# One step of a hybrid state-space, feed-forward and mixture-of-experts network

A Trainium2 kernel in raw Bass, and a series of changes to it. Each change is traced through the code, then its result is given.

The kernel runs one block with an instruction queue per engine, ordered by named counting semaphores. Dense weight tiles land in `raw_w`. The scalar queue's `split_1` and a `split_2` on Pool or the vector queue turn each tile into a high and a low part in one of three `part` slots, and the tensor queue forms three products from them. After a convolution loop, a loop over `IT` steps computes the state-space mixing while Pool streams states in and out. Grouped norms, an output projection, an FFN loop, a spatial gating stage and a run-time loop over expert items follow. PSUM banks are handed back and forth by counts such as `proj`, `o_mm`, `m_mm` and `m_free`.

## The inputs

The reference program's inputs, by name, type and shape:

~~~text
x_prompt: float32 [1, 256, 1024]
x_sample: float32 [8, 1, 1024]
state_ssm: float32 [1, 8, 32, 64, 128]
state_conv: float32 [1, 8, 3, 3072]
norm_mix: float32 [2, 1024]
norm_ffn: float32 [2, 1024]
norm_final: float32 [1024]
ssd_w_in: float32 [1, 1024, 5152]
ssd_conv_w: float32 [1, 4, 3072]
ssd_conv_b: float32 [1, 3072]
ssd_dt_bias: float32 [1, 32]
ssd_a_log: float32 [1, 32]
ssd_d: float32 [1, 32]
ssd_gnorm: float32 [1, 2048]
ssd_w_out: float32 [1, 2048, 1024]
sgu_w_in: float32 [1, 1024, 4096]
sgu_b_in: float32 [1, 4096]
sgu_ln_g: float32 [1, 2048]
sgu_ln_b: float32 [1, 2048]
sgu_w_s: float32 [1, 8, 128, 128]
sgu_b_s: float32 [1, 8, 128]
sgu_w_out: float32 [1, 2048, 1024]
ffn_w_gu: float32 [1, 1024, 5632]
ffn_w_down: float32 [1, 2816, 1024]
moe_w_router: float32 [1, 1024, 8]
moe_w_gu: float32 [1, 8, 1024, 7168]
moe_w_down: float32 [1, 8, 3584, 1024]
~~~

## The kernel

This version passes the check below. Parts that the changes do not touch are left out, as marked.

~~~python
from contextlib import ExitStack
import concourse.bass as bass
from concourse import mybir
F32 = mybir.dt.float32
F32R = mybir.dt.float32r
I32 = mybir.dt.int32
ALU = mybir.AluOpType
ACT = mybir.ActivationFunctionType
AX = mybir.AxisListType.X
P = 128
D = 1024
DT = D // P
NP_ = 256
NS = 8
T = NP_ + NS
ROWS = [P, P, NS]
DI = 2048
IT = DI // P
H = 32
G = 4
CD = 3072
CT = CD // P
FF = 2816
FT = FF // P
E = 8
FE = 3584
ET = FE // P
CAP = 128
CHUNKS = -(-T // CAP)
MORE = E * (CHUNKS - 1)
ITEMS = E + MORE + 1
SLOT = 2048
RAW = 8
RING = 7
SSD_RING = 2
PARTS = 3
ETILES = 42
SB = 3
EPS = 1e-5
FAR = 10000.0
class Order:
    def __init__(self, eng, sem):
        self.eng, self.sem, self.n, self.base = eng, sem, 0, 0
    def did(self, ins):
        ins.then_inc(self.sem, 1)
        self.n += 1
    def settle(self, but=0):
        self.eng.wait_ge(self.sem, self.base + (self.n - but))
def hybrid_step(nc, i, o):
    ctx = ExitStack()
    with ctx:
        sems = {}
        def S(name):
            if name not in sems:
                sems[name] = ctx.enter_context(nc.semaphore(name))
            return sems[name]
        def sb(name, shape, dt=F32):
            return ctx.enter_context(nc.sbuf_tensor(name, shape, dt))
# ... lines 59 to 67 left out
        V = sb("V", [P, 240])
# ... lines 69 to 71 left out
        psum = [ctx.enter_context(nc.psum_tensor(f"bank{b}", [P, 512], F32)) for b in range(8)]
        BASE = nc.sbuf_base
        A_AT, AHL_AT, ARENA_AT = BASE, BASE + 8448, BASE + 8448 + 16896
        END = nc.sbuf_usable_end
        slot7 = raw_w[:, 7, :]
        def at(name, shape, offset, dt=F32):
            n = 4
            for k in shape[1:]:
                n *= k
            assert offset + n <= END, (name, offset + n, END)
            return nc.alloc_sbuf_tensor_at(name, shape, dt, offset=offset)
# ... lines 83 to 85 left out
        ARENA = (END - ARENA_AT) // 4
# ... lines 87 to 89 left out
            def __init__(self, ap, size, at=0):
                self.ap, self.size, self.at = ap, size, at
            def take(self, n):
                self.at += n
                assert self.at <= self.size, (self.at, self.size)
                return self.ap[:, self.at - n:self.at]
        NM = [0, 8]
        NF = [16, 24]
        NFIN, GN, CB_, LG, LB = 32, 40, 56, 80, 96
        CW, BI = 112, 208
        NORM = [NM[0], NF[0], NM[1], NF[1], NFIN]
# ... lines 101 to 137 left out
        LAT = r.take(256)[0:H, :]
# ... lines 139 to 187 left out
        GT = r2.take(T)
        Sm = r2.take(3 * CAP).rearrange("p (n c) -> p n c", n=3)
        SG = r2.take(3 * CAP).rearrange("p (n c) -> p n c", n=3)
# ... lines 191 to 200 left out
        Q = r.take(3 * (E + MORE)).rearrange("p (n s) -> p n s", n=3)
        gw2 = r.take(3 * MORE).rearrange("p (n s) -> p n s", n=3)
        OJ = r.take((MORE + 1) * MORE).rearrange("p (j s) -> p j s", s=MORE)
        OX = r.take((MORE + 1) * MORE).rearrange("p (j s) -> p j s", s=MORE)
# ... lines 205 to 210 left out
        def cols(w, kt, c0, width):
            return w.rearrange("(k p) n -> p k n", p=P)[:, :, c0:c0 + width], kt, width
        XO = [16, 17, 18, 19, 20, 21, 22, 23] + list(range(16))
# ... lines 214 to 217 left out
        SSD_TILES = len(dense)
# ... lines 219 to 235 left out
        ND = len(dense)
# ... lines 237 to 240 left out
        def read(n):
            for first, count, name, made, base in (
                    (0, 20, "proj", lambda k: 2 * k + 2, 0), (20, 8, "o_mm", lambda k: k + 1, 0),
                    (28, 22, "ffn", lambda k: k + 1, 0), (50, 16, "o_mm", lambda k: k // 2 + 1, DT),
                    (66, 16, "sgu", lambda k: 2 * k + 2, 0), (82, 8, "o_mm", lambda k: k + 1, 2 * DT)):
                if n < first + count:
                    return S(name), base + made(n - first)
        def split_1(act, n):
            q, landed_ = place[n][:2] if n < ND else eslot[n - ND]
            size = dense[n][1] * dense[n][2] if n < ND else SLOT
            act.wait_ge(S(f"w{q}"), landed_)
            if n >= PARTS:
                act.wait_ge(*read(n - PARTS))
            act.activation(part[:, n % PARTS, 0, 0:size], raw_w[:, q, 0:size], ACT.Copy).then_inc(S("part1"), 1)
        def split_2(eng, n):
            q = place[n][0] if n < ND else eslot[n - ND][0]
            size = dense[n][1] * dense[n][2] if n < ND else SLOT
            eng.wait_ge(S("part1"), n + 1)
            eng.tensor_tensor(part[:, n % PARTS, 1, 0:size], raw_w[:, q, 0:size],
                              part[:, n % PARTS, 0, 0:size].bitcast(F32), ALU.subtract
                              ).then_inc(S("part2_pool" if n < SSD_TILES else "part2"), 1)
        def split_done(n):
            return (S("part2_pool"), n + 1) if n < SSD_TILES else (S("part2"), n - SSD_TILES + 1)
        gu = i["moe_w_gu"][0]
        dn = i["moe_w_down"][0]
        ED = ND - SSD_TILES
        HTR = [0, 10, 11, 12, 13, 14, 17]
        SP, GA, USES = 1, 15, 18
        block = ctx.enter_context(nc.Block())
        nk = range(DT)
        def bcast(ap, shape):
            return ap.to_broadcast(shape)
        def col1(k):
            return ident[0:H, k:k + 1].to_broadcast((H, P))
# ... lines 275 to 325 left out
        def _(pool):
# ... lines 327 to 340 left out
            for w in range(2):
                pool.dma_start(dcol[64 * w:64 * w + 64, :], sd[:, w, :].to_broadcast((64, IT)), allow_slow_non_contiguous=True).then_inc(S("cols_in"), 16)
            pool.dma_start(w00, i["sgu_w_s"][:, :, 0, 0].to_broadcast((P, 8)), allow_slow_non_contiguous=True).then_inc(S("cols_in"), 16)
            pool.dma_start(b00, i["sgu_b_s"][:, :, 0].to_broadcast((P, 8)), allow_slow_non_contiguous=True).then_inc(S("cols_in"), 16)
            pool.dma_start(o[5][0, :, 0:2, :], i["state_conv"][0, :, 1:3, :]).then_inc(S("conv_out"), 16)
            h_in = i["state_ssm"][0].rearrange("b (t w) q n -> t (w q) b n", w=2)
            h_out = o[4][0].rearrange("b (t w) q n -> t (w q) b n", w=2)
            def state_in(t):
                pool.dma_start(st[:, t % SB], h_in[t]).then_inc(S(f"st{t % SB}"), 16)
            def weighted(g):
                pool.wait_ge(S("wend_ready"), 1)
                pool.wait_ge(S("xdt_ready"), 4 * g + 4)
                if g:
                    pool.wait_ge(S("misc"), 4 + 6 * (g - 1) + 2)
                for k, c in ((0, 0), (1, 0), (2, 1)):
                    pool.tensor_tensor(
                        xsf[:, k, :].rearrange("p (h q) -> p h q", q=64),
                        Xdt[:, c, 512 * g:512 * g + 512].rearrange("p (h q) -> p h q", q=64),
                        wend[:, k, 8 * g:8 * g + 8].unsqueeze(2).to_broadcast((P, 8, 64)),
                        ALU.mult).then_inc(S("weighted"), 1)
            def start_states():
                pool.wait_ge(S("start_over"), 1)
                for t in range(SB - 1):
                    state_in(t)
            for n in range(14):
                split_2(pool, n)
                if n == 2:
                    start_states()
            weighted(0)
            for t in range(IT):
                if t % 2 == 0:
                    split_2(pool, 14 + t // 2)
                if t % 4 == 0 and t // 4 + 1 < G:
                    weighted(t // 4 + 1)
                pool.wait_ge(S("y_sample"), t + 1)
                pool.dma_start(h_out[t], st[:, t % SB]).then_inc(S(f"so{t % SB}"), 16)
                if t + SB - 1 < IT:
                    if t >= 1:
# ... lines 379 to 388 left out
            pool.wait_ge(S("conv_out"), 48)
            pool.wait_ge(S("fin_out"), 16 * G)
            pool.wait_ge(S("v_out"), 16)
        @block.scalar
        def _(act):
# ... lines 394 to 407 left out
            def norm(n, before_, ahead=lambda m: None):
                for m in range(DT):
                    ahead(m)
                    act.wait_ge(S("x_ready"), DT * n + m + 1)
                    if m >= 2 or n > 0:
                        act.wait_ge(S("sq_used"), DT * n + before_ + m - 1)
                    act.activation(sq[:, m % 2, :], xT[:, m, :], ACT.Square).then_inc(S("sq_ready"), 1)
                act.wait_ge(S("ms_ready"), n + 1)
                act.activation(rs[:, 1, :], rs[:, 0, :], ACT.Sqrt).then_inc(S("root_ready"), 1)
                if n < 3:
                    for m in nk:
                        act.wait_ge(S("a_ready"), DT * n + m + 1)
                        act.activation(ah[:, m, :], aT[:, m, :], ACT.Copy).then_inc(S("a1"), 1)
# ... lines 421 to 425 left out
            for n in range(CT):
# ... lines 427 to 434 left out
                act.activation(raw[:, n % 2, 3:259], psum[n % 2][:, 0:NP_], ACT.Copy).then_inc(S("raw_ready"), 1)
                act.activation(convS[:, XO[n], :, 3], psum[n % 2][:, NP_:T], ACT.Copy).then_inc(S("raw_ready"), 1)
                if n == 4:
                    act.wait_ge(S("dt_abs"), 1)
# ... lines 439 to 450 left out
                if n == 10:
                    for c in range(2):
                        act.wait_ge(S("misc"), c + 1)
                        act.activation(Btok[:, c, :], psum[5 + c][:, :], ACT.Copy).then_inc(S("misc_free"), 1)
                if n == 11:
                    for c in range(2):
                        act.wait_ge(S("misc"), c + 3)
                        act.activation(bcs[:, 512 * c:512 * c + 512], psum[5 + c][0:NS, :], ACT.Copy).then_inc(S("misc_free"), 1)
            act.wait_ge(S("conv_done"), CT)
            act.activation(xbc[:, 15, :], xbc[:, 15, :], ACT.Silu, bias=V[:, CB_ + 15:CB_ + 16]).then_inc(S("xbc_ready"), 1)
            fin_out = o[2][0, 0].rearrange("(g t w) q n -> g (w q) t n", g=G, w=2)
            misc = 4
            for t in range(IT + 1):
                if t < IT and t % 2 == 0:
                    split_1(act, 14 + t // 2)
                if t < IT:
                    act.wait_ge(S("proj"), CT + t + 1)
                    act.activation(zT[:, t, :], psum[(CT + t) % 2][:, 0:T], ACT.Copy).then_inc(S("z_ready"), 1)
                    if t % 4 == 0:
                        g = t // 4
                        act.wait_ge(S("misc"), misc + 1)
                        act.activation(hp, psum[5 + misc % 2][:, :], ACT.Copy).then_inc(S("misc_free"), 1)
                        misc += 1
                        act.wait_ge(S("misc"), misc + 1)
                        if g:
                            act.wait_ge(S("fin_out"), 16 * g)
                        act.activation(fin, psum[5 + misc % 2][:, :], ACT.Copy).then_inc(S("misc_free"), 1)
                        misc += 1
                        act.wait_ge(S("misc_free"), misc)
                        act.dma_start(fin_out[g], fin.rearrange("p (t n) -> p t n", t=4)).then_inc(S("fin_out"), 16)
                        if g:
                            act.wait_ge(S("y_sample"), t)
                        for w in range(2):
                            for half in range(2):
                                act.wait_ge(S("misc"), misc + 1)
                                act.activation(sbc[:, w, 4 * half:4 * half + 4, :],
                                               psum[5 + misc % 2][:, :].rearrange("p (b n) -> p b n", b=4),
                                               ACT.Copy).then_inc(S("misc_free"), 1)
                                misc += 1
                    act.wait_ge(S("seg_ready"), t + 1)
                    if t:
                        act.wait_ge(S("ce_ready"), t)
                    act.activation(el, psum[2 + t % 2][:, :].rearrange("p (h c i) -> p h c i", h=2, c=2)[:, :, 1, :],
                                   ACT.Exp).then_inc(S("el_ready"), 1)
                    if t:
                        act.wait_ge(S("m_ready"), t)
# ... lines 497 to 507 left out
            for g in range(G):
                act.activation(zT[:, 4 * g:4 * g + 4, :], zT[:, 4 * g:4 * g + 4, :], ACT.Silu).then_inc(S("gate_ready"), 1)
            for g in range(G):
                for k in range(4):
                    n = 4 * g + k
                    act.wait_ge(S("gated"), n + 1)
                    act.wait_ge(S("sq_used"), DT + n - 1)
                    act.activation(sq[:, n % 2, :], zT[:, n, :], ACT.Square).then_inc(S("sq_ready"), 1)
                act.wait_ge(S("gms_ready"), g + 1)
                act.activation(rs[:, 1, :], rs[:, 0, :], ACT.Sqrt).then_inc(S("groot_ready"), 1)
                for k in range(4):
                    n = 4 * g + k
                    act.wait_ge(S("yg_ready"), n + 1)
                    act.activation(zh[:, n, :], zT[:, n, :], ACT.Copy).then_inc(S("yg1"), 1)
            norm(1, IT, lambda m: split_1(act, 22 + m) if m else None)
            act.dma_start(wsr, i["sgu_w_s"][0].rearrange("g i j -> i g j")).then_inc(S("ws_in"), 16)
            act.dma_start(bsr, i["sgu_b_s"][0]).then_inc(S("bs_in"), 16)
            act.wait_ge(S("fin_out"), 16 * G)
            for n in range(FT + 1):
                if n < FT:
                    split_1(act, SSD_TILES + n + 2)
                    act.wait_ge(S("ffn"), n + 1)
                    if n >= 2:
                        act.wait_ge(S("ffn_h"), n - 1)
                    act.activation(fs[:, n % 2, :], psum[2 * (n % 2)][:, 0:T], ACT.Silu).then_inc(S("ffn_silu"), 1)
                if n:
                    act.wait_ge(S("ffn_h"), n)
                    act.activation(hh[:, n - 1, :], hf[:, (n - 1) % 2, :], ACT.Copy).then_inc(S("ffn_h1"), 1)
            D0 = SSD_TILES + FT
            def ahead_down(m):
                split_1(act, D0 + 2 * m + 2)
                split_1(act, D0 + 2 * m + 3)
# ... lines 540 to 571 left out
            with act.Fori(0, n_items) as item:
                def first_part(use, out):
                    act.wait_ge(S("m_mm"), item * USES + (2 + use + 1))
                    act.activation(out.rearrange("p m c -> p (m c)"), psum[6 + use % 2][:, :], ACT.Copy).then_inc(S("m1"), 1)
# ... lines 576 to 595 left out
                for half in range(2):
                    act.activation(yt[:, 512 * half:512 * half + 512], psum[4 + half][:, :], ACT.Copy).then_inc(S("e_y"), 1)
            norm(4, 2 * IT)
        @block.tensor
        def _(pe):
# ... lines 601 to 603 left out
            tr(psum[5][:, 0:112], vrow[0:112, 0, :], ident[0:112, 0:112])
            tr(psum[5][:, 112:240], vrow[:, 1, :], ident[:, :]).then_inc(S("vec_tr"), 1)
            pe.wait_ge(S("x_in"), 32)
            for m in nk:
# ... lines 608 to 614 left out
            pe.wait_ge(S("vec_ready"), 1)
            for half in range(2):
                for t in range(12):
                    ins = tr(psum[5 + half][:, 24 * t:24 * t + 24], crow[:, P * (12 * half + t):P * (12 * half + t) + P],
                             ident[0:24, 0:24])
                ins.then_inc(S("crow_tr"), 1)
            def sum_square(n, before_, m):
                pe.wait_ge(S("sq_ready"), DT * n + before_ + m + 1)
                mm(psum[7][:, 0:T], ones[:, :], sq[:, m % 2, :], start=(m == 0), stop=(m == DT - 1)).then_inc(S("sq_used"), 1)
            def weight(n):
                _, kt, width = dense[n]
                pe.wait_ge(*split_done(n))
                return [part[:, n % PARTS, u, 0:kt * width].rearrange("p (k n) -> p k n", k=kt) for u in range(2)]
            def product(out, w, x, start, stop):
                mm(out, w[0], x[0], start=start, stop=False)
                mm(out, w[1], x[0], start=False, stop=False)
                return mm(out, w[0], x[1], start=False, stop=stop)
            def dense_tile(bank, w, c, x, start=True, stop=True, k0=0, ready=lambda k: None):
                kt = w[0].shape[1]
                for k in range(kt):
                    ready(k)
                    ins = product(psum[bank][:, 0:T], [u[:, k, c:c + P] for u in w], [u[:, k0 + k, :] for u in x],
                                  start and k == 0, stop and k == kt - 1)
                return ins
            a12 = (ah, al)
            for m in nk:
                sum_square(0, 0, m)
            pe.wait_ge(S("wdt_in"), 16)
            pe.wait_ge(S("convS_ready"), 2)
            for k in nk:
                pe.wait_ge(S("a_ready"), k + 1)
                ins = mm(psum[6][0:H, 0:T], wdt[:, k, :], aT[:, k, :], start=(k == 0), stop=(k == DT - 1))
            ins.then_inc(S("dt_mm"), 1)
            def xtr(q):
                pe.wait_ge(S("xbc_ready"), 8 + q + 1)
                if q >= 2:
                    pe.wait_ge(S("xdt_ready"), q - 1)
                for c in range(2):
                    ins = tr(psum[2 + q % 2][:, P * c:P * c + P], xbc[:, q, P * c:P * c + P], ident[:, :])
                ins.then_inc(S("xtr"), 1)
            for n in range(CT):
# ... lines 656 to 669 left out
                if n == 9:
                    pe.wait_ge(S("spread_ready"), 1)
                    mm(psum[6][:, 256:512], halves, dspr, start=True, stop=True).then_inc(S("sexp_mm"), 1)
                if n == 10:
                    pe.wait_ge(S("xbc_ready"), 8)
# ... lines 675 to 691 left out
                        ins.then_inc(S("misc"), 1)
                    pe.wait_ge(S("cbm_ready"), 2)
                if n >= 12:
                    xtr(n - 12)
            for q in range(12, IT):
                xtr(q)
            misc = 4
            for t in range(IT + 1):
                if t < IT:
                    n = CT + t
                    if t % 2 == 0:
                        w = weight(n // 2)
                    if t >= 2:
                        pe.wait_ge(S("z_ready"), t - 1)
                    if t == 0:
                        pe.wait_ge(S("raw_ready"), 2 * CT)
                    dense_tile(n % 2, w, P * (n % 2), a12).then_inc(S("proj"), 1)
                if t:
                    u = t - 1
                    pe.wait_ge(S("m_ready"), u + 1)
                    pe.wait_ge(S("ce_ready"), u + 1)
                    if u >= 1:
                        pe.wait_ge(S("y_done"), u)
                    if u % 4 == 0:
# ... lines 716 to 724 left out
                if t < IT:
                    if t % 4 == 0:
# ... lines 727 to 729 left out
                        pe.wait_ge(S("misc_free"), misc - 1)
                        mm(psum[5 + misc % 2][:, :], Btok[:, 0, gs], xsf[:, 0, :], start=True, stop=True).then_inc(S("misc"), 1)
                        misc += 1
                        pe.wait_ge(S("misc_free"), misc - 1)
# ... lines 734 to 742 left out
                                for b in range(4):
                                    ins = mm(psum[5 + misc % 2][:, P * b:P * b + P],
                                             ident[0:NS, 4 * half + b:4 * half + b + 1].to_broadcast((NS, P)),
                                             bcs[:, 512 * w_ + P * g:512 * w_ + P * g + P], start=True, stop=True)
                                ins.then_inc(S("misc"), 1)
                                misc += 1
                    if t >= 2:
                        pe.wait_ge(S("seg_ready"), t - 1)
                        pe.wait_ge(S("el_ready"), t - 1)
                    if t == 0:
                        pe.wait_ge(S("xdt_ready"), IT)
                    for h in range(2):
                        ins = mm(psum[2 + t % 2][:, 256 * h:256 * h + 256], col1(2 * t + h), LAT, start=True, stop=True)
                    ins.then_inc(S("la"), 1)
            pe.wait_ge(S("tail_ready"), 1)
            for q in range(6):
                pe.wait_ge(S("misc_free"), misc - (1 if q else 0))
                for k in range(4):
                    ins = tr(psum[5 + misc % 2][0:11, P * k:P * k + P], tail[:, 4 * q + k, :], ident[:, :])
                ins.then_inc(S("misc"), 1)
                misc += 1
            for g in range(G):
                if g:
                    pe.wait_ge(S("gms_ready"), g)
                for k in range(4):
                    pe.wait_ge(S("sq_ready"), DT + 4 * g + k + 1)
                    mm(psum[7][:, 0:T], ones[:, :], sq[:, k % 2, :], start=(k == 0), stop=(k == 3)).then_inc(S("sq_used"), 1)
            def out_proj(n0, per, x, ready, n, before_):
                xbase = DT * n
                for m in nk:
                    if m >= 2:
                        pe.wait_ge(S("x_ready"), xbase + m - 1)
                    for c in range(per):
                        w = weight(n0 + per * m + c)
                        kt = w[0].shape[1]
                        ins = dense_tile(m % 2, w, 0, x, start=(c == 0), stop=(c == per - 1), k0=kt * c,
                                         ready=lambda k: pe.wait_ge(S(ready), kt * c + k + 1) if m == 0 else None)
                    ins.then_inc(S("o_mm"), 1)
                    if m:
                        sum_square(n, before_, m - 1)
                sum_square(n, before_, DT - 1)
            pe.wait_ge(S("z_ready"), IT)
            out_proj(20, 1, (zh, zl), "yg2", 1, IT)
            n0 = SSD_TILES
            pe.wait_ge(S("a2"), 2 * DT)
            for p in range(FT):
                w = weight(n0 + p)
                if p >= 2:
                    pe.wait_ge(S("ffn_h"), p - 1)
                for u in range(2):
                    ins = dense_tile(2 * (p % 2) + u, w, P * u, a12)
                ins.then_inc(S("ffn"), 1)
            pe.wait_ge(S("ffn_h"), FT - 1)
            out_proj(n0 + FT, 2, (hh, hl), "ffn_h2", 2, IT)
            n0 += FT + 16
            pe.wait_ge(S("ws_in"), 16)
            for half in range(2):
                for g in range(4):
                    ins = tr(psum[4 + half][:, P * g:P * g + P], wsr[:, 4 * half + g, :], ident[:, :])
                ins.then_inc(S("ws_tr"), 1)
            def vtr(t):
                pe.wait_ge(S("vn_ready"), t + 1)
                if t >= 2:
                    pe.wait_ge(S("vtok_ready"), t - 1)
                for c in range(2):
                    ins = tr(psum[4 + t % 2][:, P * c:P * c + P], vT[:, t, P * c:P * c + P], ident[:, :])
                ins.then_inc(S("vtr"), 1)
            for n in range(2 * IT):
# ... lines 811 to 822 left out
                if n >= IT + 1:
                    t = n - IT - 1
                    pe.wait_ge(S("sq_ready"), 3 * DT + IT + t + 1)
                    mm(psum[6][:, 0:T], ones[:, :], sq[:, t % 2, :], start=(t == 0), stop=False).then_inc(S("sq_used"), 1)
            pe.wait_ge(S("sq_ready"), 3 * DT + 2 * IT)
            mm(psum[6][:, 0:T], ones[:, :], sq[:, 1, :], start=False, stop=True).then_inc(S("sq_used"), 1)
            pe.wait_ge(S("wsT_ready"), 2)
            for t in range(IT):
# ... lines 831 to 843 left out
                    pe.wait_ge(S("sp_done"), t - 1)
                for c in range(2):
                    out = psum[2 + t % 2][:, P * c:P * c + P]
                    mm(out, vtok[:, c, P * t:P * t + P], wsT[:, g, :], start=True, stop=False)
                    ins = mm(out, ident[0:8, g:g + 1].to_broadcast((8, P)), bsr, start=False, stop=True)
                ins.then_inc(S("sp_mm"), 1)
            out_proj(n0 + 16, 1, (uh, ul), "u2", 3, 2 * IT)
            pe.wait_ge(S("wr_in"), 16)
            for n in range(3):
                for k in nk:
                    if n == 0:
                        pe.wait_ge(S("a_ready"), 3 * DT + k + 1)
                    ins = mm(psum[4][0:ROWS[n], 8 * n:8 * n + 8], aT[:, k, P * n:P * n + ROWS[n]], wr[:, k, :],
# ... lines 857 to 873 left out
            def gather(free):
                for half in range(2):
                    free(half)
                    for k in range(4):
                        m = 4 * half + k
                        for n in range(3):
                            ins = mm(psum[6 + (half + GA) % 2][:, CAP * k:CAP * k + CAP],
                                     atok[0:ROWS[n], n, P * m:P * m + P], Sm[0:ROWS[n], n, :],
                                     start=(n == 0), stop=(n == 2))
                    ins.then_inc(S("m_mm"), 1)
            def spread(item, u0):
                pe.wait_ge(S("m_free"), item * USES + (u0 + 1))
                for n in range(3):
                    ins = tr(psum[6 + u0 % 2][:, P * n:P * n + ROWS[n]], SG[0:ROWS[n], n, :], ident[0:ROWS[n], 0:ROWS[n]])
                ins.then_inc(S("m_mm"), 1)
                pe.wait_ge(S("e_y"), item * 2 + 2)
                pe.wait_ge(S("m_free"), item * USES + (2 + u0 + 1))
                for m in nk:
                    if m:
                        pe.wait_ge(S("m_free"), item * USES + (u0 + 1 + m + 1))
                    mm(psum[6 + (u0 + 1 + m) % 2][:, 0:T], yt[:, P * m:P * m + P], GT, start=True, stop=True).then_inc(S("m_mm"), 1)
            pe.wait_ge(S("atok_ready"), 6)
            pe.nop().then_inc(S("w_used"), 1)
            pe.wait_ge(S("s_ready"), 1)
            for half in range(2):
                for k in range(4):
                    m = 4 * half + k
                    for n in range(3):
                        ins = mm(psum[6 + half][:, CAP * k:CAP * k + CAP], atok[0:ROWS[n], n, P * m:P * m + P],
                                 Sm[0:ROWS[n], n, :], start=(n == 0), stop=(n == 2))
                ins.then_inc(S("m_mm"), 1)
            pe.wait_ge(S("items_ready"), 1)
            n_items = pe.value_load(iti[0:1, ITEMS:ITEMS + 1], min_val=E, max_val=E + MORE)
            with pe.Fori(0, n_items) as item:
                def tile(s_):
                    pe.wait_ge(S("part2"), item * ETILES + (ED + s_ + 1))
                    return [part[:, s_ % PARTS, u, :].rearrange("p (k n) -> p k n", k=4 if s_ < 28 else 2) for u in range(2)]
                def turn(j):
                    u = HTR[j]
                    pe.wait_ge(S("e_h"), item * 7 + (j + 1))
                    pe.wait_ge(S("m_free"), item * USES + (u + 1))
                    for k in range(4):
                        ins = tr(psum[6 + u % 2][:, P * k:P * k + P], hx[:, j % 2, P * k:P * k + P], ident[:, :])
                    ins.then_inc(S("m_mm"), 1)
                pe.wait_ge(S("x2"), item * 2 + 2)
                for j in range(7):
# ... lines 920 to 928 left out
                                mm(out, x[0], w[1][:, k, :], start=False, stop=False)
                                ins = mm(out, x[1], w[0][:, k, :], start=False, stop=(half == 1 and k == 3))
                            ins.then_inc(S("w_used"), 1)
                    if j:
                        turn(j - 1)
                    if j == 1:
                        spread(item, SP)
                pe.wait_ge(S("s_ready"), item + 2)
                gather(lambda half: pe.wait_ge(S("m_free"), item * USES + (GA + half + 1)))
                turn(6)
                for q in range(14):
                    w = tile(28 + q)
                    for kk in range(2):
# ... lines 942 to 945 left out
                            out = psum[4 + half][:, :]
                            c = slice(512 * half, 512 * half + 512)
                            mm(out, hEh[:, kf, :], w[0][:, kk, c], start=(kf == 0), stop=False)
                            mm(out, hEh[:, kf, :], w[1][:, kk, c], start=False, stop=False)
                            ins = mm(out, hEl[:, kf, :], w[0][:, kk, c], start=False, stop=(kf == ET - 1))
                    ins.then_inc(S("w_used"), 1)
            spread(n_items, 0)
            for m in nk:
                sum_square(4, 2 * IT, m)
            for n in range(3):
                for half in range(2):
                    u = 2 * n + half
                    if u >= 2:
                        pe.wait_ge(S("yrow_ready"), u - 1)
                    for k in range(4):
# ... lines 961 to 966 left out
        def _(dve):
            own = Order(dve, S("dve_own"))
            tt, ts, stt = dve.tensor_tensor, dve.tensor_scalar, dve.scalar_tensor_tensor
            def step(ins):
                own.did(ins)
                own.settle()
# ... lines 973 to 977 left out
            def inverse(root, bank, width):
                ts(rs[:, 0, :], psum[bank][:, 0:T], 1.0 / width, EPS, ALU.mult, ALU.add).then_inc(S(root[0]), 1)
                dve.wait_ge(S(root[1]), root[2])
                step(dve.reciprocal(rs[:, 0, :], rs[:, 1, :]))
            def norm(n, before_):
                dve.wait_ge(S("sq_used"), DT * (n + 1) + before_)
                inverse(("ms_ready", "root_ready", n + 1), 7, D)
                for m in range(DT + 1):
                    if m < DT:
                        c = NORM[n] + m
                        stt(out=aT[:, m, :], in0=xT[:, m, :], scalar=V[:, c:c + 1], in1=rs[:, 0, :],
                            op0=ALU.mult, op1=ALU.mult).then_inc(S("a_ready"), 1)
                    if m and n < 3:
                        dve.wait_ge(S("a1"), DT * n + m)
                        tt(al[:, m - 1, :], aT[:, m - 1, :], ah[:, m - 1, :].bitcast(F32), ALU.subtract).then_inc(S("a2"), 1)
# ... lines 993 to 1030 left out
            def xdt(q):
                dve.wait_ge(S("xtr"), q + 1)
                tt(Xdt[:, :, P * q:P * q + P].rearrange("p c (h d) -> p c h d", h=2),
                   psum[2 + q % 2][:, 0:256].rearrange("p (c h d) -> p c h d", c=2, h=2),
                   dtk_v[:, 0, :, 2 * q:2 * q + 2].unsqueeze(3).to_broadcast((P, 2, 2, 64)),
                   ALU.mult).then_inc(S("xdt_ready"), 1)
# ... lines 1037 to 1097 left out
            def y_out(u):
                dve.wait_ge(S("y_mm"), u + 1)
                stt(out=xbc[:, u, 0:NP_], in0=xbc[:, u, 0:NP_], scalar=dcol[:, u:u + 1], in1=psum[4][:, 0:256],
                    op0=ALU.mult, op1=ALU.add).then_inc(S("y_done"), 1)
# ... lines 1102 to 1152 left out
            for g in range(G):
                dve.wait_ge(S("sq_used"), DT + 4 * g + 4)
                if g:
                    dve.wait_ge(S("yg_ready"), 4 * g)
                inverse(("gms_ready", "groot_ready", g + 1), 7, DI // G)
                for k in range(4):
                    n = 4 * g + k
                    stt(out=zT[:, n, :], in0=zT[:, n, :], scalar=V[:, GN + n:GN + n + 1], in1=rs[:, 0, :],
                        op0=ALU.mult, op1=ALU.mult).then_inc(S("yg_ready"), 1)
                for k in range(4):
                    n = 4 * g + k
                    dve.wait_ge(S("yg1"), n + 1)
                    tt(zl[:, n, :], zT[:, n, :], zh[:, n, :].bitcast(F32), ALU.subtract).then_inc(S("yg2"), 1)
            dve.nop().then_inc(S("ssd_over"), 1)
            def residual(n, ahead):
                for m in nk:
                    ahead(m)
                    dve.wait_ge(S("o_mm"), DT * (n - 1) + m + 1)
                    tt(xT[:, m, :], xT[:, m, :], psum[m % 2][:, 0:T], ALU.add).then_inc(S("x_ready"), 1)
                dve.wait_ge(S("x_ready"), DT * (n + 1))
            residual(1, lambda m: split_2(dve, 22 + m) if 22 + m >= SSD_TILES else None)
            norm(1, IT)
            dve.wait_ge(S("fin_out"), 16 * G)
            for n in range(FT + 1):
                if n < FT:
                    split_2(dve, SSD_TILES + n + 2)
                    dve.wait_ge(S("ffn_silu"), n + 1)
                    if n >= 2:
                        dve.wait_ge(S("ffn_h2"), n - 1)
                    tt(hf[:, n % 2, :], fs[:, n % 2, :], psum[2 * (n % 2) + 1][:, 0:T], ALU.mult).then_inc(S("ffn_h"), 1)
                if n:
                    dve.wait_ge(S("ffn_h1"), n)
                    tt(hl[:, n - 1, :], hf[:, (n - 1) % 2, :], hh[:, n - 1, :].bitcast(F32), ALU.subtract).then_inc(S("ffn_h2"), 1)
            D0 = SSD_TILES + FT
            def ahead_down(m):
                split_2(dve, D0 + 2 * m + 2)
                split_2(dve, D0 + 2 * m + 3)
# ... lines 1190 to 1205 left out
            dve.wait_ge(S("v_centred"), IT)
            dve.wait_ge(S("sq_used"), 3 * DT + 2 * IT)
            inverse(("vms_ready", "vroot_ready", 1), 6, DI)
            for t in range(IT):
# ... lines 1210 to 1261 left out
            def first_max(src, m, oh):
                step(dve.tensor_reduce(m, src, AX, ALU.max))
                step(tt(eq, src, m.unsqueeze(2).to_broadcast(wide), ALU.is_equal))
                step(tt(eq, eq, rev.unsqueeze(1).to_broadcast(wide), ALU.mult))
                step(dve.tensor_reduce(mx, eq, AX, ALU.max))
                step(tt(oh, eq, mx.unsqueeze(2).to_broadcast(wide), ALU.is_equal))
# ... lines 1268 to 1316 left out
            def chosen(j):
                for n in range(3):
                    ins = ts(Sm[:, n, :], iota, Aall[:, n, bass.ds(j, 1)], None, ALU.is_equal)
                    own.did(ins)
# ... lines 1321 to 1327 left out
                dve.wait_ge(S("m1"), half + 1)
                tt(xl[:, 4 * half:4 * half + 4, :].rearrange("p m c -> p (m c)"), psum[6 + half][:, :],
                   xh[:, 4 * half:4 * half + 4, :].rearrange("p m c -> p (m c)").bitcast(F32),
                   ALU.subtract).then_inc(S("x2"), 1)
            dve.wait_ge(S("x2"), 2)
            dve.nop().then_inc(S("m_free"), 2)
            def spread(item, u0):
                dve.wait_ge(S("m_mm"), item * USES + (2 + u0 + 1))
                dve.tensor_copy(GT, psum[6 + u0 % 2][:, 0:T]).then_inc(S("m_free"), 1)
                for m in nk:
                    u = u0 + 1 + m
                    dve.wait_ge(S("m_mm"), item * USES + (2 + u + 1))
                    tt(xT[:, m, :], xT[:, m, :], psum[6 + u % 2][:, 0:T], ALU.add).then_inc(S("m_free"), 1)
            before_loop = own.n
            STEPS = 6 + 9
            with dve.Fori(0, n_items) as item:
                own.base, own.n = item * STEPS + before_loop, 0
                def second_part(use, nth, out, first, sem):
                    dve.wait_ge(S("m1"), item * 9 + (2 + nth + 1))
                    own.did(tt(out.rearrange("p m c -> p (m c)"), psum[6 + use % 2][:, :],
                               first.rearrange("p m c -> p (m c)").bitcast(F32), ALU.subtract))
                    own.settle()
                    dve.nop().then_inc(S("m_free"), 1)
                    dve.nop().then_inc(S(sem), 1)
                for s_ in range(ETILES):
# ... lines 1353 to 1359 left out
                        dve.wait_ge(S("e_silu"), item * 7 + (j + 1))
                        tt(hx[:, j % 2, :], es[:, j % 2, :], psum[2 * (j % 2) + 1][:, :], ALU.mult).then_inc(S("e_h"), 1)
                    if s_ % 4 == 0 and 8 <= s_ <= 28:
                        j = s_ // 4 - 2
                        second_part(HTR[j], j, hEl[:, 4 * j:4 * j + 4, :], hEh[:, 4 * j:4 * j + 4, :], "h2")
                    if s_ == 8:
                        spread(item, SP)
                        for n in range(3):
                            own.did(ts(SG[:, n, :], iota, Aall[:, n, bass.ds(item, 1)],
                                       Gall[:, n, bass.ds(item, 1)], ALU.is_equal, ALU.mult))
                        chosen(item + 1)
                        own.settle()
                        dve.nop().then_inc(S("s_ready"), 1)
                    if s_ == 28:
                        for half in range(2):
                            c = slice(4 * half, 4 * half + 4)
                            second_part(GA + half, 6 + half, xl[:, c, :], xh[:, c, :], "x2")
                    if s_ == 29:
                        second_part(HTR[6], 8, hEl[:, 24:28, :], hEh[:, 24:28, :], "h2")
                assert own.n == STEPS, own.n
            spread(n_items, 0)
            dve.wait_ge(S("m_free"), n_items * USES + (2 + 9))
            dve.nop().then_inc(S("x_ready"), DT)
            norm(4, 2 * IT)
            for u in range(6):
                n, half = u // 2, u % 2
                dve.wait_ge(S("yrow_tr"), u + 1)
                dve.tensor_copy(yrow[0:ROWS[n], n, 512 * half:512 * half + 512], psum[half][0:ROWS[n], :]).then_inc(S("yrow_ready"), 1)
            dve.wait_ge(S("yrow_ready"), 6)
            dve.nop().then_inc(S("y_stored"), 1)
_OUTS = [(1, 256, 1024), (8, 1, 1024), (1, 1, 32, 64, 128), (1, 1, 3, 3072), (1, 8, 32, 64, 128), (1, 8, 3, 3072), (1, 8, 1, 2048)]
_INS = ["x_prompt", "x_sample", "state_ssm", "state_conv", "norm_mix", "norm_ffn", "norm_final",
# ... lines 1392 to 1394 left out
def kernel(**inputs):
# ... lines 1396 to 1401 left out
    for name in _INS:
        a = _np.ascontiguousarray(inputs[name])
        arrays[f"in_{name}_dram"] = a
        ins[name] = nc.dram_tensor(f"in_{name}_dram", a.shape, _mybir.dt.from_np(a.dtype), kind="ExternalInput").ap()
    outs = [nc.dram_tensor(f"out_{n}_dram", s, _mybir.dt.float32, kind="ExternalOutput").ap() for n, s in enumerate(_OUTS)]
# ... lines 1407 to 1410 left out
~~~

## The check

Each version is built for the chip and then run in the instruction-level simulator with its race detector on. The run must end, and the outputs must be finite and agree with the reference within bounds. A version can fail by a data race (a PSUM bank conflict among them), a semaphore race, a deadlock, NaN or inf, wrong values, a read of memory that it has not written, or a refusal by the build. The simulator fills memory that was never written with NaN and refuses most reads of bytes that still belong to an earlier tile.

## Change 1, to the kernel above

~~~diff
--- before.py
+++ after.py
@@ -1172,7 +1172,6 @@
                 dve.wait_ge(S("x_ready"), DT * (n + 1))
             residual(1, lambda m: split_2(dve, 22 + m) if 22 + m >= SSD_TILES else None)
             norm(1, IT)
-            dve.wait_ge(S("fin_out"), 16 * G)
             for n in range(FT + 1):
                 if n < FT:
                     split_2(dve, SSD_TILES + n + 2)
~~~

The change removes the vector queue's wait for `fin_out` at `16 * G` ahead of the FFN loop, while the scalar queue keeps its own wait for it. Two things are to be checked: whether the writes of `hf` and `hl` are ordered behind the `fin_out` transfers through `ffn_silu` and `ffn_h1`, and whether the `split_2` calls ahead of the first `ffn_silu` wait write no bytes of `fin`.

Each of the four transfers adds 16 to `fin_out`, so `16 * G` is 64. The scalar queue keeps its wait for 64 ahead of its own FFN loop. Every write of `hf` stands behind `dve.wait_ge(S("ffn_silu"), n + 1)`, and `ffn_silu` is raised by the Silu into `fs` inside that loop. Every write of `hl` stands behind `dve.wait_ge(S("ffn_h1"), n)`, raised by the copy into `hh` in the same loop. The Trainium skill's page "PSUM — Partial Sum Buffer" calls the ScalarE queue strict FIFO, so neither count can rise before 64 is seen. Both buffers are ordered.

The `read` table starts the `ffn` tiles at 28, which is `SSD_TILES`, so the first `split_2` in the vector loop takes tile 30. It opens with `eng.wait_ge(S("part1"), n + 1)`, a wait for 31. The scalar callbacks in `norm(1, ...)` end at tile 29, which brings `part1` to 30. The 31st increment is `split_1(act, SSD_TILES + n + 2)` at `n` = 0, again behind the scalar `fin_out` wait. Wherever `fin` lies, this split writes after the transfers are done.

Verdict: it passes the check.

Result: the version passed the check.

## Change 2, to the kernel above

~~~diff
--- before.py
+++ after.py
@@ -881,17 +881,17 @@
                                      atok[0:ROWS[n], n, P * m:P * m + P], Sm[0:ROWS[n], n, :],
                                      start=(n == 0), stop=(n == 2))
                     ins.then_inc(S("m_mm"), 1)
-            def spread(item, u0):
-                pe.wait_ge(S("m_free"), item * USES + (u0 + 1))
+            def spread(item):
+                pe.wait_ge(S("m_free"), item * USES + (SP + 1))
                 for n in range(3):
-                    ins = tr(psum[6 + u0 % 2][:, P * n:P * n + ROWS[n]], SG[0:ROWS[n], n, :], ident[0:ROWS[n], 0:ROWS[n]])
+                    ins = tr(psum[6 + SP % 2][:, P * n:P * n + ROWS[n]], SG[0:ROWS[n], n, :], ident[0:ROWS[n], 0:ROWS[n]])
                 ins.then_inc(S("m_mm"), 1)
                 pe.wait_ge(S("e_y"), item * 2 + 2)
-                pe.wait_ge(S("m_free"), item * USES + (2 + u0 + 1))
+                pe.wait_ge(S("m_free"), item * USES + (2 + SP + 1))
                 for m in nk:
                     if m:
-                        pe.wait_ge(S("m_free"), item * USES + (u0 + 1 + m + 1))
-                    mm(psum[6 + (u0 + 1 + m) % 2][:, 0:T], yt[:, P * m:P * m + P], GT, start=True, stop=True).then_inc(S("m_mm"), 1)
+                        pe.wait_ge(S("m_free"), item * USES + (SP + 1 + m + 1))
+                    mm(psum[6 + (SP + 1 + m) % 2][:, 0:T], yt[:, P * m:P * m + P], GT, start=True, stop=True).then_inc(S("m_mm"), 1)
             pe.wait_ge(S("atok_ready"), 6)
             pe.nop().then_inc(S("w_used"), 1)
             pe.wait_ge(S("s_ready"), 1)
@@ -932,7 +932,7 @@
                     if j:
                         turn(j - 1)
                     if j == 1:
-                        spread(item, SP)
+                        spread(item)
                 pe.wait_ge(S("s_ready"), item + 2)
                 gather(lambda half: pe.wait_ge(S("m_free"), item * USES + (GA + half + 1)))
                 turn(6)
@@ -949,7 +949,7 @@
                             mm(out, hEh[:, kf, :], w[1][:, kk, c], start=False, stop=False)
                             ins = mm(out, hEl[:, kf, :], w[0][:, kk, c], start=False, stop=(kf == ET - 1))
                     ins.then_inc(S("w_used"), 1)
-            spread(n_items, 0)
+            spread(n_items)
             for m in nk:
                 sum_square(4, 2 * IT, m)
             for n in range(3):
@@ -1331,11 +1331,11 @@
                    ALU.subtract).then_inc(S("x2"), 1)
             dve.wait_ge(S("x2"), 2)
             dve.nop().then_inc(S("m_free"), 2)
-            def spread(item, u0):
-                dve.wait_ge(S("m_mm"), item * USES + (2 + u0 + 1))
-                dve.tensor_copy(GT, psum[6 + u0 % 2][:, 0:T]).then_inc(S("m_free"), 1)
+            def spread(item):
+                dve.wait_ge(S("m_mm"), item * USES + (2 + SP + 1))
+                dve.tensor_copy(GT, psum[6 + SP % 2][:, 0:T]).then_inc(S("m_free"), 1)
                 for m in nk:
-                    u = u0 + 1 + m
+                    u = SP + 1 + m
                     dve.wait_ge(S("m_mm"), item * USES + (2 + u + 1))
                     tt(xT[:, m, :], xT[:, m, :], psum[6 + u % 2][:, 0:T], ALU.add).then_inc(S("m_free"), 1)
             before_loop = own.n
@@ -1363,7 +1363,7 @@
                         j = s_ // 4 - 2
                         second_part(HTR[j], j, hEl[:, 4 * j:4 * j + 4, :], hEh[:, 4 * j:4 * j + 4, :], "h2")
                     if s_ == 8:
-                        spread(item, SP)
+                        spread(item)
                         for n in range(3):
                             own.did(ts(SG[:, n, :], iota, Aall[:, n, bass.ds(item, 1)],
                                        Gall[:, n, bass.ds(item, 1)], ALU.is_equal, ALU.mult))
@@ -1377,8 +1377,8 @@
                     if s_ == 29:
                         second_part(HTR[6], 8, hEl[:, 24:28, :], hEh[:, 24:28, :], "h2")
                 assert own.n == STEPS, own.n
-            spread(n_items, 0)
-            dve.wait_ge(S("m_free"), n_items * USES + (2 + 9))
+            spread(n_items)
+            dve.wait_ge(S("m_free"), n_items * USES + (2 + SP + 9))
             dve.nop().then_inc(S("x_ready"), DT)
             norm(4, 2 * IT)
             for u in range(6):
~~~

The change drops the `u0` argument of `spread` on the tensor and vector queues, so that the call after the loop numbers its uses from `SP` as the calls inside do. Two things are to be checked: whether both queues pick the same `psum` bank for every use, and whether `m_mm` and `m_free` reach each count that the call after the loop waits for.

On both queues the transposes and the copy into `GT` use `psum[6 + SP % 2]`, bank 7. The products use `psum[6 + (SP + 1 + m) % 2]`, and the vector queue reads `psum[6 + u % 2]` with `u = SP + 1 + m`, starting at bank 6. The banks agree for all nine uses.

With N for `n_items`, both `m_mm` and `m_free` start the loop at 2 and gain `USES`, 18, per trip, so both stand at 18N + 2 after it. Inside a trip `turn(0)` takes use 0, and `spread` begins at use 1. After the loop no `turn` comes first.

The tensor queue passes its wait for `m_free` at 18N + 2, and its transposes bring `m_mm` to 18N + 3. The vector queue waits for `m_mm` at 18N + 4 before the copy into `GT`. The next increment is the first `yt` product, behind `pe.wait_ge(S("m_free"), item * USES + (2 + SP + 1))`, also 18N + 4. `m_free` stays at 18N + 2, because its next increment is that same copy. Each queue waits for the other.

Verdict: it deadlocks.

Result: the version deadlocked.

~~~text
DeadlockException: Deadlock detected!
simulate(): machine quiescent with 14 timeline(s) still parked — deadlock:
  Core 0: DVE waits for PE, PE waits for DVE.
  The program has branches, so an instruction said to be still to come may never run.
  Core 0: DVE is stuck at I-12058 (TensorCopy, kernel.py:1336): m_mm (Sem196) is 147 and must be >= 148. PE I-9187 (Matmult, kernel.py:894) would add 1, but PE is stuck at it; 7 more instructions would add to it.
  Core 0: PE is stuck at I-9187 (Matmult, kernel.py:894): m_free (Sem235) is 146 and must be >= 148. DVE I-12058 (TensorCopy, kernel.py:1336) would add 1, but DVE is stuck at it; 8 more instructions would add to it.
[cut]
~~~

## Change 3, to the kernel above

~~~diff
--- before.py
+++ after.py
@@ -460,12 +460,13 @@
             act.activation(xbc[:, 15, :], xbc[:, 15, :], ACT.Silu, bias=V[:, CB_ + 15:CB_ + 16]).then_inc(S("xbc_ready"), 1)
             fin_out = o[2][0, 0].rearrange("(g t w) q n -> g (w q) t n", g=G, w=2)
             misc = 4
+            split_1(act, 14)
             for t in range(IT + 1):
-                if t < IT and t % 2 == 0:
-                    split_1(act, 14 + t // 2)
                 if t < IT:
                     act.wait_ge(S("proj"), CT + t + 1)
                     act.activation(zT[:, t, :], psum[(CT + t) % 2][:, 0:T], ACT.Copy).then_inc(S("z_ready"), 1)
+                    if t % 2 == 1 and t < IT - 1:
+                        split_1(act, 15 + t // 2)
                     if t % 4 == 0:
                         g = t // 4
                         act.wait_ge(S("misc"), misc + 1)
@@ -513,12 +514,12 @@
                     act.wait_ge(S("gated"), n + 1)
                     act.wait_ge(S("sq_used"), DT + n - 1)
                     act.activation(sq[:, n % 2, :], zT[:, n, :], ACT.Square).then_inc(S("sq_ready"), 1)
-                act.wait_ge(S("gms_ready"), g + 1)
-                act.activation(rs[:, 1, :], rs[:, 0, :], ACT.Sqrt).then_inc(S("groot_ready"), 1)
-                for k in range(4):
-                    n = 4 * g + k
-                    act.wait_ge(S("yg_ready"), n + 1)
-                    act.activation(zh[:, n, :], zT[:, n, :], ACT.Copy).then_inc(S("yg1"), 1)
+                for g_ in ([g - 1] if g else []) + ([g] if g == G - 1 else []):
+                    act.wait_ge(S("gms_ready"), g_ + 1)
+                    act.activation(rs[:, 1, :], rs[:, 0, :], ACT.Sqrt).then_inc(S("groot_ready"), 1)
+                    for n in range(4 * g_, 4 * g_ + 4):
+                        act.wait_ge(S("yg_ready"), n + 1)
+                        act.activation(zh[:, n, :], zT[:, n, :], ACT.Copy).then_inc(S("yg1"), 1)
             norm(1, IT, lambda m: split_1(act, 22 + m) if m else None)
             act.dma_start(wsr, i["sgu_w_s"][0].rearrange("g i j -> i g j")).then_inc(S("ws_in"), 16)
             act.dma_start(bsr, i["sgu_b_s"][0]).then_inc(S("bs_in"), 16)
~~~

The change moves the scalar queue's `split_1` calls for tiles 15 to 21 earlier, and runs each group's squares before the preceding group's square root and `zh` copies. Two things are to be checked: whether each moved `split_1` finds its `part` slot released without blocking work it depends on, and whether the `sq_used`, `gms_ready` and `yg1` waits can all be met in the new order.

At odd `t` the moved call takes tile `15 + t // 2`. Its slot's last user is `read(12 + t // 2)`, `proj` at `2 * (12 + t // 2) + 2`, which equals `CT + t + 1`. The scalar queue waited for that very count before its copy into `zT`, and it raised `z_ready` ahead of the split, so the slot is free and the tensor bank released. With t = 2j + 1, the call also waits for tile 15 + j to land in `raw_w`, which could hang on the splits of earlier tiles. Pool reaches tile 14 + j, the last of those, after `y_sample` waits of at most 2j, which concern steps the scalar queue has finished.

Squares 4 and 5 need `sq_used` at `DT` + 3 and `DT` + 4, all from group 0. Square 6 needs `DT` + 5, so group 1 must start behind `gms_ready` at 1. `inverse` raises that with its first instruction, before its `groot_ready` wait, so no root is needed. The vector loop that waits for the roots does not raise `gated`.

Square 10 needs `gms_ready` at 2, which follows `yg1` at 4. Group 0's `zh` copies are issued ahead of it. Square 14 needs `gms_ready` at 3 and so `yg1` at 8, from group 1's copies, also ahead. The last trip runs groups 2 and 3 in order, so every wait can be met.

Verdict: it passes the check.

Result: the version passed the check.
